# A change to a kernel

A Trainium2 kernel in raw Bass. Each change is traced through the code before it is run; then its result is given, and at the end why.

## The inputs

From the reference program:

~~~python
D_MODEL = 1024
BATCH = 1
SEQ = 128
DEPTH = 2
DEC_BATCH = 1
DEC_SEQ = 512
PAST_LEN = 128
GRID_W = 64
HY_W = 256
HY_ORDER = 2
N_BANDS = 8
POS_EMB = 1 + 2 * N_BANDS
FILT_HID = 64
N_HEADS = 8
Q_LORA = 256
KV_LORA = 128
NOPE_DIM = 64
ROPE_DIM = 32
V_DIM = 64
ROPE_BASE = 10000.0
Q_BLOCK = 128
FN_GROUPS = 4
FN_GROUP_W = 64
FN_W = FN_GROUPS * FN_GROUP_W
N_BRANCH = 3
D_FF = 2816
EPS = 1e-6
IN_COLS = 3 * HY_W + Q_LORA + KV_LORA + ROPE_DIM + FN_W + N_BRANCH * D_MODEL
kernel_name = 'hybrid_hyena_mla_fnet_diffusion_step'
_drawn_inputs = setup_inputs
def setup_inputs(seed: int = 0) -> dict:
    key = jax.random.key(seed)
    ks = jax.random.split(key, 32)
    f32 = jnp.float32
    def nrm(k, shape, scale=1.0):
        return jax.random.normal(k, shape, f32) * scale
    D = D_MODEL
    return {
        'x_prompt': nrm(ks[0], (BATCH, SEQ, D)),
        'x_sample': nrm(ks[1], (DEC_BATCH, DEC_SEQ, D)),
        'cache_ckv': nrm(ks[2], (DEC_BATCH, DEPTH, PAST_LEN, KV_LORA)),
        'cache_krope': nrm(ks[3], (DEC_BATCH, DEPTH, PAST_LEN, ROPE_DIM)),
        'c': nrm(ks[4], (DEC_BATCH, D)),
        'c_ctx': nrm(ks[5], (D,)),
        'w_ada': nrm(ks[6], (DEPTH, D, 9 * D), 0.5 * D ** -0.5),
        'b_ada': nrm(ks[7], (DEPTH, 9 * D), 0.01),
        'norm_g': 1.0 + nrm(ks[8], (DEPTH, 3, D), 0.05),
        'w_ffn_up': nrm(ks[9], (DEPTH, 2, D, 2 * D_FF), D ** -0.5),
        'w_ffn_down': nrm(ks[10], (DEPTH, 2, D_FF, D), D_FF ** -0.5),
        'w_in': nrm(ks[11], (DEPTH, D, IN_COLS), D ** -0.5),
        'hy_conv_w': nrm(ks[12], (DEPTH, 3, 3 * HY_W), 3 ** -0.5),
        'hy_conv_b': nrm(ks[13], (DEPTH, 3 * HY_W), 0.01),
        'hy_filt_w1': nrm(ks[14], (DEPTH, POS_EMB, FILT_HID), POS_EMB ** -0.5),
        'hy_filt_b1': nrm(ks[15], (DEPTH, FILT_HID), 0.1),
        'hy_filt_w2': nrm(ks[16], (DEPTH, FILT_HID, FILT_HID), FILT_HID ** -0.5),
        'hy_filt_b2': nrm(ks[17], (DEPTH, FILT_HID), 0.1),
        'hy_filt_w3': nrm(ks[18], (DEPTH, FILT_HID, 2 * HY_ORDER * HY_W), FILT_HID ** -0.5),
        'hy_skip': nrm(ks[19], (DEPTH, HY_ORDER, HY_W), 0.5),
        'w_hy_out': nrm(ks[20], (DEPTH, HY_W, D), HY_W ** -0.5),
        'q_norm_g': 1.0 + nrm(ks[21], (DEPTH, Q_LORA), 0.05),
        'w_qb': nrm(ks[22], (DEPTH, Q_LORA, N_HEADS * (NOPE_DIM + ROPE_DIM)), Q_LORA ** -0.5),
        'kv_norm_g': 1.0 + nrm(ks[23], (DEPTH, KV_LORA), 0.05),
        'w_kvb': nrm(ks[24], (DEPTH, KV_LORA, N_HEADS * (NOPE_DIM + V_DIM)), KV_LORA ** -0.5),
        'w_mla_o': nrm(ks[25], (DEPTH, N_HEADS * V_DIM, D), (N_HEADS * V_DIM) ** -0.5),
        'w_fnet': nrm(ks[26], (DEPTH, FN_W, D), FN_W ** -0.5),
        'w_out': nrm(ks[27], (DEPTH, D, D), D ** -0.5),
        'final_g': 1.0 + nrm(ks[28], (D,), 0.05),
    }
def setup_inputs(seed=0):
    import zlib
    import numpy as np
    out = dict(_drawn_inputs(seed))
    spreads = {}
    factors = {'cache_ckv': 8.0,
     'cache_krope': 8.0,
     'b_ada': 3.813,
     'hy_conv_b': 23.735,
     'hy_filt_b1': 6.957,
     'hy_filt_b2': 5.897,
     'q_norm_g': 8.0}
    for name, (base, spread) in spreads.items():
        noise = np.random.default_rng([zlib.crc32(name.encode()), seed]).standard_normal(out[name].shape)
        drawn = base * np.exp(spread * noise) if base else spread * noise
        out[name] = __import__('jax').numpy.asarray(drawn.astype(out[name].dtype))
    for name, factor in factors.items():
        out[name] = (out[name] * factor).astype(out[name].dtype)
    return out
~~~

## The kernel

This version passes the check below. Parts that the changes do not touch are left out, as marked.

~~~python
import math
from contextlib import ExitStack
from itertools import accumulate
import numpy as np
import concourse.bass as bass
import concourse.mybir as mybir
F32 = mybir.dt.float32
F32R = mybir.dt.float32r
ALU = mybir.AluOpType
ACT = mybir.ActivationFunctionType
AX = mybir.AxisListType
P = 128
D = 1024
KT = D // P
TL, TC = 512, 128
T = TL + TC
TH = T // 2
# ... lines 18 to 40 left out
ADA_TILES = 72
# ... lines 42 to 47 left out
NCST = _at
SM_C, SM_S, SM_CI, SM_SI, SM_BD, SM_FC, SM_FS, NSM = 0, 128, 256, 384, 512, 768, 896, 1024
HALVES = [[(0, TH, 0)], [(TH, TL, 0), (TL, T, 1)]]
TOKEN_COLS = [(0, 0), (P, 0), (TH - P, TH - 2 * P)]
# ... lines 52 to 64 left out
ROUNDED = list(accumulate(kind != "kept" for kind in KINDS))
LOW_POOL = list(accumulate(kind == "table" for kind in KINDS))
LOW_ARRIVED = [16 * sum(KINDS[q] == "kept" for q in range(p % SLOTS, p + 1, SLOTS)) for p in range(len(KINDS))]
# ... lines 68 to 73 stand in the diff
def walk(n, first=False, last=False):
    steps = [(i, j) for i in range(n) for j in range(2)]
    if first:
# ... lines 77 to 82 left out
def head_order():
# ... lines 84 to 98 left out
    done, first, fills, out, busy = {}, {}, 0, [], []
    for at, (what, n) in enumerate(order):
# ... lines 101 to 121 left out
    for at, (what, n) in enumerate(order):
# ... lines 123 to 136 left out
class Due:
    def __init__(self, start=()):
        self.n = dict(start)
    def __call__(self, sem, k=1):
        self.n[sem.name] = self.n.get(sem.name, 0) + k
        return self.n[sem.name]
# ... lines 143 to 149 stand in the diff
            return ctx.enter_context(nc.semaphore(name))
        base = (nc.sbuf_base + 63) // 64 * 64
        def place(at, *specs):
            out = []
            for name, shape, dt in specs:
                out.append(nc.alloc_sbuf_tensor_at(name, shape, dt, offset=at))
                at += 4 * int(np.prod(shape[1:]))
                at = (at + 31) // 32 * 32
            return out, at
        (h, raw, whi), at = place(base, ("h", [P, KT, T], F32), ("raw", [P, SLOTS, PANEL], F32), ("whi", [P, SLOTS, PANEL], F32R))
        (wlo,), _ = place(base + 4 * KT * T, ("wlo", [P, SLOTS, PANEL], F32R))
        SM0 = at
        (smh, sml, cs_t, pr, ada, gm), at = place(
            at, ("small_hi", [P, NSM], F32R), ("small_lo", [P, NSM], F32R), ("constants", [P, NCST], F32),
            ("params", [P, NPAR], F32), ("ada_t", [P, DEPTH * ADA_TILES, 2], F32), ("norm_scale", [P, 24, 2], F32))
# ... lines 165 to 170 stand in the diff
        (nh, nl), at = place(N0, ("n_hi", [P, KT, T], F32R), ("n_lo", [P, KT, T], F32R))
        W0 = at
        (sg, hf, acc, sq, tn, cb, adaw), end1 = place(
# ... lines 174 to 180 stand in the diff
        UP = T + 4
        (upad,), H0 = place(wt, ("conv_pad", [P, 2, UP], F32))
        (ft,), end2 = place(H0, ("features", [P, T], F32))
        (hid2,), _ = place(H0, ("filter_hidden", [P, T], F32))
# ... lines 185 to 188 left out
        (fnh,), _ = place(X0, ("fnet_in_hi", [P, 2, T], F32R))
        (fah, fal), _ = place(N0, ("fnet_mid_hi", [P, 5, 512], F32R), ("fnet_mid_lo", [P, 5, 512], F32R))
        (fnl,), _ = place(XL, ("fnet_in_lo", [P, 2, T], F32R))
        (mz, mz2), _ = place(X0 + 6 * XT, ("sin_h", [P, T], F32), ("sin_z", [P, T], F32))
        (mk, mr), _ = place(XL + 6 * XT, ("sin_k", [P, T], F32), ("sin_r", [P, T], F32))
        (ab,), _ = place(X0 + 6 * XT, ("abs_taps", [P, 5, HYW], F32))
        (sd,), _ = place(XL + 6 * XT, ("taps", [P, 2, 2 * HYW], F32))
        (asd,), _ = place(X0 + 2 * XT, ("taps_abs", [P, 2, 2 * HYW], F32))
        (fh0, fl0), _ = place(base, ("filter0_hi", [P, 5, 2 * HYW], F32R), ("filter0_lo", [P, 5, 2 * HYW], F32R))
        (fh1, fl1, fq0, fq1), _ = place(
            N0, ("filter1_hi", [P, 5, 2 * HYW], F32R), ("filter1_lo", [P, 5, 2 * HYW], F32R),
            ("filter0_freq", [P, 5, 2 * HYW], F32), ("filter1_freq", [P, 5, 2 * HYW], F32))
        fhs, fls, fqs = (fh0, fh1), (fl0, fl1), (fq0, fq1)
        (uh, ul, art), _ = place(base, ("u_hi", [P, 5, HYW], F32R), ("u_lo", [P, 5, HYW], F32R), ("att_scaled", [P, 3, T], F32))
        (yh,), _ = place(X0 + 2 * XT, ("spec_hi", [P, 10, HYW], F32R))
        (yl,), _ = place(XL + 2 * XT, ("spec_lo", [P, 10, HYW], F32R))
        (asq_q,), _ = place(X0 + 6 * XT, ("att_sq_q", [P, 2, T], F32))
        (asq_kv,), _ = place(XL + 6 * XT, ("att_sq_kv", [P, T], F32))
        (kro, krt0), _ = place(XL, ("k_roped", [P, T], F32), ("k_rope_tmp", [P, TL], F32))
        (pth, ptl), _ = place(base, ("probs_t_hi", [P, 5, TL], F32R), ("probs_t_lo", [P, 5, TL], F32R))
        (vh, vl, krt), _ = place(SM0, ("v_hi", [P, KEYS], F32R), ("v_lo", [P, KEYS], F32R), ("q_rope_tmp", [P, TL], F32))
# ... lines 210 to 212 left out
        (qh,), _ = place(X0 + 6 * XT, ("q_hi", [P, 2, T], F32R))
        (ql,), _ = place(XL + 6 * XT, ("q_lo", [P, 2, T], F32R))
        (gs0, gs1), _ = place(X0, ("gate_out0", [P, T], F32), ("gate_out1", [P, T], F32))
        (gs2, pch, pcl), _ = place(XL, ("gate_out2", [P, T], F32), ("ctx_probs_hi", [P, TC], F32R), ("ctx_probs_lo", [P, TC], F32R))
# ... lines 217 to 219 left out
        (gb, yc, prod), _ = place(W0, ("gates", [P, 3, 3, T], F32), ("mixed", [P, 2, T], F32), ("branch", [P, T], F32))
        tps = ctx.enter_context(nc.psum_tensor("tile_psum", [P, 2, 2, 512], F32))
        mps = ctx.enter_context(nc.psum_tensor("misc_psum", [P, 2, 2, 512], F32))
# ... lines 223 to 226 left out
        def cst(name):
            return cs_t[:, CST[name][0]:CST[name][1]]
# ... lines 229 to 231 left out
        ident, ones, eps = cst("ident"), cst("ones"), cst("eps")
        scaled = [tn[:, b // 2, b % 2 * TH:(b % 2 + 1) * TH] for b in range(4)]
        sq_half = [sq[:, b * TH:(b + 1) * TH] for b in range(2)]
# ... lines 235 to 245 stand in the diff
        tile_free = [sem(f"tile_free{s}") for s in range(2)]
        misc_done = [sem(f"misc_done{s}") for s in range(2)]
        misc_free = [sem(f"misc_free{s}") for s in range(2)]
        dve_own = sem("dve_own")
        consts_in, small_in, par_in = sem("constants_in"), sem("small_in"), sem("params_in")
        x_in, c_in, feat_in = sem("x_in"), sem("c_in"), sem("features_in")
        small_hi, small_split = sem("small_hi"), sem("small_split")
        silu_out, c_kept, c_back = sem("silu_c_out"), sem("c_kept"), sem("c_back")
        sin_in, sin_out = sem("sin_in"), sem("sin_out")
        sq_out, sq_used, sum_ready = sem("squares_out"), sem("squares_used"), sem("sq_sum_ready")
        sums_done, rms_out, inv_ready = sem("token_sums_done"), sem("rms_out"), sem("inv_rms_ready")
# ... lines 257 to 266 left out
        conv_in, conv_used, v_ready = sem("conv_in"), sem("conv_used"), sem("v_ready")
# ... lines 268 to 296 left out
            def tile(self):
                s, self.tiles = self.tiles % 2, self.tiles + 1
                return Slot(s, tile_done[s], tile_free[s], self.due)
            def misc(self):
                s, self.miscs = self.miscs % 2, self.miscs + 1
                return Slot(s, misc_done[s], misc_free[s], self.due)
        block = ctx.enter_context(nc.Block())
        @block.tensor
        def _(pe):
# ... lines 306 to 335 left out
            def tile():
                return taken(slots.tile()).s
            def taken(slot):
                pe.wait_ge(slot.free, slot.reusable_at)
                return slot
            def misc_slot():
                return taken(slots.misc())
            def misc():
                return misc_slot().s
            def all_read(frees):
                for f in frees:
                    pe.wait_ge(f, due.now(f) + 1)
            def xs_of(hi, lo, k):
                return [(hi[:, k, j * TH:(j + 1) * TH], lo[:, k, j * TH:(j + 1) * TH]) for j in range(2)]
            def gemm(p, b0, hi, lo, k0, n, each=None, low=False):
# ... lines 351 to 362 left out
                ins.then_inc(t.done, 1)
# ... lines 364 to 372 left out
            def coming(sem, n):
                now = due.now(sem)
                due(sem, n)
                return lambda k: (sem, now + (k + 1))
            held, norms_open = {}, {}
            def pair(i, j, n, hi, lo, each=None, mid=None):
# ... lines 379 to 396 left out
                ins.then_inc(t.done, 1)
                if j == 1:
                    freed[p] = (t.done, t.done_at)
            def token_sums(j):
                norms_open[j] = m = taken(slots.misc())
                pe.wait_ge(sum_ready, due(sum_ready))
                for c, (a, _) in enumerate(TOKEN_COLS):
                    ins = pe.matmul(mps[:, m.s, 0, 2 * c:2 * c + 2], acc[:, j * TH + a:j * TH + a + P], ones[:, 0:2], start=True, stop=True)
                ins.then_inc(sums_done, 1)
            def spread(j):
# ... lines 407 to 411 left out
                ins.then_inc(m.done, 1)
            def from_norm():
                now = due.now(n_ready)
# ... lines 415 to 422 left out
            def end(steps, n, hi, lo):
                for i, j in steps[-6:]:
                    early = (i, j) == (1, 1)
# ... lines 426 to 428 left out
            def ffn(opened=False):
                coming_n = from_norm()
                for c, n in enumerate(CHUNKS):
                    steps = walk(n, first=c == 0)
                    now = due.now(hid_ready)
# ... lines 434 to 439 left out
                    for i, j in down[:2] if c == 2 else down:
                        pair(i, j, n, xh, xl, (lambda k: (hid_ready, now + steps.index((k, j)) + 1)) if i == 0 else None)
                    if c == 2:
                        end(down, n, xh, xl)
            def transposes(src, tiles):
                m = misc()
                for c in range(2):
# ... lines 447 to 454 stand in the diff
                def filter_mlp(w, src, kk, mm=FHID):
                    m = misc()
                    for j in range(2):
                        ins = pe.matmul(mps[0:mm, m, j, 0:TH], w[0:kk, :], src[0:kk, j * TH:(j + 1) * TH],
# ... lines 459 to 503 left out
                def to_channels(w_of, small_at, each=None):
                    ts = [taken(slots.tile()), taken(slots.tile())]
                    for part in range(2):
# ... lines 507 to 519 left out
                        for c in range(2):
# ... lines 521 to 523 left out
                            if part == 1:
                                ins.then_inc(ts[c].done, 1)
# ... lines 526 to 630 left out
                for what, n in HEAD_ORDER:
                    h_, qt = n // 5, n % 5
                    s = panel0 + n // 2 * 4
                    if what == "Q":
# ... lines 635 to 641 left out
                        ins.then_inc(t.done, 1)
                    elif what == "K":
                        keys[n] = m = taken(slots.misc())
                        ks = [slice(0, KEYS // 2), slice(KEYS // 2, KEYS)]
                        mm3([mps[:, m.s, j, 0:KEYS // 2] for j in range(2)], blk(s, 4 + n % 2),
                            [(ckh[:, j], ckl[:, j]) for j in ks], True, True).then_inc(m.done, 1)
                    elif what == "V":
# ... lines 649 to 654 left out
                        ins.then_inc(m.done, 1)
                        freed[s] = (m.done, m.done_at)
                    elif what == "S":
                        if qt == 0:
                            pe.wait_ge(keys[h_].free, keys[h_].free_at)
# ... lines 660 to 669 left out
                    elif what == "T":
# ... lines 671 to 674 left out
                        ins.then_inc(t.done, 1)
                    elif what == "P":
                        for t in (turned, vals):
                            pe.wait_ge(t.free, t.free_at)
# ... lines 679 to 683 left out
                        mm3([tps[:, t.s, 1, 0:TC]], (vh[:, TL:T], vl[:, TL:T]), [(pch[:, :], pcl[:, :])], True, True)\
                            .then_inc(t.done, 1)
# ... lines 686 to 701 left out
                ffn()
            token_sums(1)
            spread(1)
# ... lines 705 to 724 stand in the diff
                s, cols = p % SLOTS, WIDTH.get(KINDS[p], PANEL)
                if p >= SLOTS:
                    sp.wait_ge(*freed[p - SLOTS])
                    if KINDS[p - SLOTS] == "table":
                        sp.wait_ge(table_kept[TABLE_OF[p - SLOTS]], 32)
                if KINDS[p] == "kept":
                    sp.wait_ge(table_kept[TABLE_OF[p]], 32)
                    sp.dma_start(whi[:, s, :].bitcast(F32), t_keep[TABLE_OF[p], 0]).then_inc(loaded[s], 16)
                    sp.dma_start(wlo[:, s, :].bitcast(F32), t_keep[TABLE_OF[p], 1]).then_inc(low_loaded[s], 16)
                else:
                    sp.dma_start(raw[:, s, 0:cols], src).then_inc(loaded[s], 16)
                if p >= 2:
                    ada_load(ADA_STEP[p - 2])
            def ffn(l, f):
                at_up = (l * 2 + f) * HT
                for c, n in enumerate(CHUNKS):
                    for i in range(n):
# ... lines 742 to 755 stand in the diff
                    load(w_mix[l * 6 + i])
                for t in TABLE_ORDER:
                    load(tables[t])
# ... lines 759 to 767 left out
            for j in range(2):
                for k in range(KT):
                    sp.wait_ge(y_ready, j * KT + k + 1)
                    sp.dma_start(y_out[:, k, j * TH:(j + 1) * TH], h[:, k, j * TH:(j + 1) * TH]).then_inc(stored, 16)
            sp.wait_ge(stored, 2 * 16 * KT + DEPTH * 32)
# ... lines 773 to 815 left out
        def _(act):
# ... lines 817 to 819 left out
            def round_panel():
                p = at[0]
                at[0] += 1
                if p < len(KINDS) and KINDS[p] != "kept":
                    r, cols = p % SLOTS, WIDTH.get(KINDS[p], PANEL)
                    act.wait_ge(loaded[r], 16 * (p // SLOTS + 1))
                    act.activation(whi[:, r, 0:cols], raw[:, r, 0:cols], ACT.Copy).then_inc(hi_ready, 1)
            def seen(slot):
                act.wait_ge(slot.done, slot.done_at)
                return slot
            def tile():
                return seen(slots.tile())
            def misc():
                return seen(slots.misc())
            def tile2(t, g=False):
                return tps[:, t.s, :, 0:TH]
            def square(m, t=None):
                if t is not None:
                    act.wait_ge(t.free, t.free_at)
                act.activation(sq[:, :], h[:, m, :], ACT.Square).then_inc(sq_out, 1)
            def root(out, width, m, ready):
                act.activation(halves(out), mps[:, m.s, :, 0:TH], ACT.Sqrt, bias=eps, scale=1.0 / width).then_inc(ready, 1)
            hi_made = [0]
            def token_root(j):
                slots.misc()
                act.wait_ge(sums_done, due(sums_done))
                m = (slots.miscs - 1) % 2
                act.activation(rs[:, 3 * j:3 * j + 3], mps[:, m, 0, 0:6:2], ACT.Sqrt, bias=eps, scale=1.0 / D).then_inc(rms_out, 1)
            def norm_hi(layer, i, j, ks):
                for k in ks:
                    act.wait_ge(t_ready, due(t_ready))
                    src = scaled[hi_made[0] % 4]
                    hi_made[0] += 1
                    for a, b, g in HALVES[j]:
                        ins = act.activation(nh[:, k, a:b], src[:, a - j * TH:b - j * TH], ACT.Identity,
                                             bias=ada[:, layer * ADA_TILES + 24 * i + k, g:g + 1])
                    ins.then_inc(hi_out, 1)
                    due(n_ready)
# ... lines 858 to 864 stand in the diff
            def into_h():
                for i, j in walk(4):
                    slots.tile()
                    if j == 0:
                        round_panel()
# ... lines 870 to 888 left out
            def ffn(norm, last):
                for c, n in enumerate(CHUNKS):
                    for i, j in walk(n, first=c == 0):
                        t = tile()
                        tok = slice(j * TH, (j + 1) * TH)
                        act.activation(sg[:, i % 2, tok], tps[:, t.s, 0, 0:TH], ACT.Silu).then_inc(sg_out, 1)
                        act.wait_ge(t.free, t.free_at)
# ... lines 896 to 898 left out
                        if c == 0 and (i, j) == (0, 0):
                            norm_hi(*norm, 1, range(4))
                        if c == 0 and (i, j) == (1, 0):
                            norm_hi(*norm, 1, range(4, KT))
                    if c == 2:
                        into_h_last(*last)
                    else:
# ... lines 906 to 937 stand in the diff
                    t = tile()
                    for c in range(2):
                        split_hi(fnh[:, c, j * TH:(j + 1) * TH], tps[:, t.s, c, 0:TH])
# ... lines 941 to 970 left out
                act.wait_ge(n_ready, due.now(n_ready))
                act.dma_start(ft[:, :], feats).then_inc(feat_in, 16)
# ... lines 973 to 1001 left out
                act.activation(halves(krr[FHID:P, :]), tps[FHID:P, t.s, :, 0:TH], ACT.Copy).then_inc(t.free, 1)
# ... lines 1003 to 1006 left out
                act.wait_ge(t.free, t.free_at)
                act.dma_start(krope_out[l], krr[FHID:FHID + ROPE, TL:T]).then_inc(stored, 16)
                act.wait_ge(n_spilled, due(n_spilled, 32))
                def filter_(o, f):
                    m = misc()
                    act.activation(fqs[o][:, f, :], mps[:, m.s, 0, :], ACT.Copy).then_inc(m.free, 1)
                def turn(o, t):
                    if (o, t) == (1, 0):
                        act.wait_ge(fn_lo[0].free, fn_lo[0].free_at)
# ... lines 1016 to 1028 left out
                def squares():
                    act.wait_ge(norm_slot[0].free, norm_slot[0].free_at)
# ... lines 1031 to 1033 left out
                    act.activation(asq_kv[:, :], kvr[:, :], ACT.Square).then_inc(asq_ready, 1)
# ... lines 1035 to 1055 left out
                def inverse(o):
# ... lines 1057 to 1066 left out
                    act.dma_start(ckv_out[l], art[:, 2, TL:T]).then_inc(stored, 16)
# ... lines 1068 to 1090 left out
                def gate_job(q):
# ... lines 1092 to 1096 left out
                    act.activation(gate_out[q // 2 % 3][:, q % 2 * TH:(q % 2 + 1) * TH], tps[:, 1, q % 2, 0:TH], ACT.Copy).then_inc(fill_free, 1)
                for what, n in HEAD_ORDER:
                    h_, qt = n // 5, n % 5
                    if what == "Q":
# ... lines 1101 to 1103 left out
                        act.activation(qf[R, TL:T], tps[R, t.s, 1, TL - TH:TH], ACT.Copy).then_inc(q_copy, 1)
# ... lines 1105 to 1148 left out
                if l + 1 < DEPTH:
                    act.dma_start(pr[:, :], par[l + 1]).then_inc(par_in, 16)
                into_h_last(l, 2)
                ffn((l, 2), (l + 1, 0))
            act.wait_ge(c_kept, 16)
        @block.vector
# ... lines 1155 to 1161 stand in the diff
                if p < len(KINDS) and KINDS[p] not in ("table", "kept"):
                    r, cols = p % SLOTS, WIDTH.get(KINDS[p], PANEL)
                    dve.wait_ge(hi_ready, ROUNDED[p])
                    dve.tensor_tensor(wlo[:, r, 0:cols], raw[:, r, 0:cols], whi[:, r, 0:cols].bitcast(F32), ALU.subtract)\
                        .then_inc(lo_dve, 1)
            def own(ins):
                ins.then_inc(dve_own, 1)
                dve.wait_ge(dve_own, due(dve_own))
            def seen(slot):
                dve.wait_ge(slot.done, slot.done_at)
                return slot
            def tile():
                return seen(slots.tile())
            def misc():
                return seen(slots.misc())
# ... lines 1177 to 1182 left out
            def add_square():
                dve.wait_ge(sq_out, due(sq_out))
                dve.tensor_tensor(acc[:, :], acc[:, :], sq[:, :], ALU.add).then_inc(sq_used, 1)
                dve.wait_ge(sq_used, due(sq_used))
            norm_made = []
            def open_norm(j):
                m = slots.misc()
                dve.wait_ge(rms_out, due(rms_out))
                dve.reciprocal(rr[:, 3 * j:3 * j + 3], rs[:, 3 * j:3 * j + 3]).then_inc(inv_ready, 1)
                due(inv_ready)
                return m
            def normalise(layer, i, j, m, ks):
                def scale(k):
                    if len(norm_made) >= 4:
                        dve.wait_ge(n_ready, norm_made[-4])
                    norm_made.append(due(n_ready))
                    out = scaled[(len(norm_made) - 1) % 4]
                    for a, b, g in HALVES[j]:
                        at = slice(a - j * TH, b - j * TH)
                        ins = dve.scalar_tensor_tensor(out=out[:, at], in0=h[:, k, a:b], scalar=gm[:, 8 * i + k, g:g + 1],
                                                       in1=mps[:, m.s, 1, at], op0=ALU.mult, op1=ALU.mult)
                    ins.then_inc(t_ready, 1)
                    return out, due(t_ready)
                if ks[0] == 0:
                    seen(m)
                coming = [scale(ks[0])]
                for k in ks:
                    if k != ks[-1]:
                        coming.append(scale(k + 1))
                    t, made = coming.pop(0)
                    dve.wait_ge(t_ready, made)
                    if k + 1 == KT:
                        dve.sem_inc(m.free, 1)
                    dve.wait_ge(hi_out, due(hi_out))
                    for a, b, g in HALVES[j]:
                        ins = dve.scalar_tensor_tensor(out=nl[:, k, a:b], in0=t[:, a - j * TH:b - j * TH],
                                                       scalar=ada[:, layer * ADA_TILES + 24 * i + k, g:g + 1],
                                                       in1=nh[:, k, a:b].bitcast(F32), op0=ALU.add, op1=ALU.subtract)
                    ins.then_inc(n_ready, 1)
            def finish(j, m):
                seen(m)
                fg = cst("final_g")
                for k in range(KT):
                    hs = h[:, k, j * TH:(j + 1) * TH]
                    dve.scalar_tensor_tensor(out=hs, in0=hs, scalar=fg[:, k:k + 1], in1=mps[:, m.s, 1, 0:TH],
                                             op0=ALU.mult, op1=ALU.mult).then_inc(y_ready, 1)
            def ada_tiles(n):
                for _ in range(n):
                    t = tiles_done[0]
# ... lines 1232 to 1244 stand in the diff
                                             accum_out=ada[:, t, 1:2]).then_inc(ada_used, 1)
            def section(layer, j):
                sec = slice(layer * ADA_TILES + 8 * j, layer * ADA_TILES + 8 * j + 8)
                b_ada = cst("b_ada")[:, sec].unsqueeze(2).broadcast_to([P, 8, 2])
                dve.wait_ge(ada_used, sec.stop)
                own(dve.tensor_tensor(ada[:, sec, :], ada[:, sec, :], b_ada, ALU.add))
# ... lines 1251 to 1257 left out
            def ada_step(n):
                for _ in range(n):
                    ada_tiles(1)
                    if tiles_done[0] % 8 == 0 and tiles_done[0] > made[0]:
                        made[0] = tiles_done[0]
                        section((made[0] - 1) // ADA_TILES, (made[0] - 1) % ADA_TILES // 8)
            def sum_squares(i, j):
# ... lines 1265 to 1271 left out
                ins.then_inc(sq_used, 1)
                dve.wait_ge(sq_used, due(sq_used))
                if i == 3:
                    dve.sem_inc(sum_ready, 1)
            def update(section, i, j):
# ... lines 1277 to 1284 left out
                dve.wait_ge(t.free, t.free_at)
# ... lines 1286 to 1291 left out
            def into_h_last(section, plan, layer, norm):
# ... lines 1293 to 1306 left out
                m0 = open_norm(0)
# ... lines 1308 to 1323 left out
            def ffn(f, norm, m1, last):
                plan = ADA_PLAN[f]
                for c, n in enumerate(CHUNKS):
                    for i, j in walk(n, first=c == 0):
# ... lines 1328 to 1330 left out
                        dve.tensor_tensor(hf[:, i % 2, tok], sg[:, i % 2, tok], tps[:, t.s, 1, 0:TH], ALU.mult).then_inc(t.free, 1)
                        dve.wait_ge(t.free, t.free_at)
# ... lines 1333 to 1340 left out
                        if c == 0 and (i, j) == (1, 0):
                            normalise(*norm, 1, m1, range(4, KT))
                    if c == 2:
                        m1 = into_h_last(2 if f == 0 else 8, plan[n:], *last)
                    else:
                        into_h(2 if f == 0 else 8, plan[n:])
                    plan = plan[n + 4:]
# ... lines 1348 to 1370 stand in the diff
                def fnet_lo(j):
                    t = tile()
                    tok = slice(j * TH, (j + 1) * TH)
                    dve.wait_ge(op_hi, due(op_hi, 2))
                    for c in range(2):
                        ins = dve.tensor_tensor(fnl[:, c, tok], tps[:, t.s, c, 0:TH], fnh[:, c, tok].bitcast(F32), ALU.subtract)
# ... lines 1377 to 1388 left out
                def mlp(n):
# ... lines 1390 to 1392 left out
                    dve.tensor_scalar(halves(mz2[F, :]), mps[F, m.s, :, 0:TH], bias[F, :], None, ALU.add).then_inc(m.free, 1)
                    dve.wait_ge(m.free, m.free_at)
# ... lines 1395 to 1403 left out
                for c in range(6):
                    if c == 0:
                        dve.wait_ge(conv_in, due(conv_in, 4))
                        dve.wait_ge(t10.free, t10.free_at)
                        dve.wait_ge(t11.free, t11.free_at)
                    elif c > 1:
# ... lines 1410 to 1413 left out
                        dve.wait_ge(t.free, t.free_at)
# ... lines 1415 to 1433 left out
                dve.sem_inc(v_ready, 1)
                dve.sem_inc(v_ready, 1)
# ... lines 1436 to 1449 left out
                def taps(o, t):
# ... lines 1451 to 1454 left out
                    dve.tensor_tensor(both.rearrange("p (a c) -> p a c", a=2), mps[:, m.s, 0, :].rearrange("p (a c) -> p a c", a=2),
                                      decay[:, t * HYW:(t + 1) * HYW].unsqueeze(1).broadcast_to([P, 2, HYW]), ALU.mult).then_inc(taps_ready, 1)
                    dve.wait_ge(taps_ready, due(taps_ready))
                    dve.sem_inc(m.free, 1)
# ... lines 1459 to 1462 left out
                def norms(o):
                    m = misc()
                    iv = inv[:, 4 * o:4 * o + 4]
                    dve.tensor_scalar(iv, mps[:, m.s, 0, 0:8:2], EPS, None, ALU.add).then_inc(m.free, 1)
                    dve.wait_ge(m.free, m.free_at)
# ... lines 1468 to 1503 left out
                        dve.tensor_tensor(ckl[:, T:KEYS], prm("ckv"), ckh[:, T:KEYS].bitcast(F32), ALU.subtract).then_inc(low_split, 1)
# ... lines 1505 to 1566 left out
                for what, n in HEAD_ORDER:
# ... lines 1568 to 1596 left out
                    elif what == "N":
                        m = scored[n]
                        w = TL + PAST if qt < 4 else TC
                        dve.wait_ge(m.free, m.free_at)
                        own(dve.reciprocal(stat[:, c:c + 1], stat[:, 6 + c:7 + c]))
                        p = probs(n)[:, 0:w]
                        dve.tensor_scalar(p, p, stat[:, c:c + 1], None, ALU.mult).then_inc(prob_ready, 1)
# ... lines 1604 to 1614 left out
                dve.sem_inc(heads_done, 1)
                for m in range(KT):
                    dve.wait_ge(gate_on, due(gate_on))
                    y = yc[:, m % 2, :]
                    for at_b, (b, _, _) in enumerate(PROJECTIONS):
# ... lines 1620 to 1623 left out
                        dve.wait_ge(t.free, t.free_at)
                        if at_b == 1:
                            own(dve.tensor_tensor(y, y, prod[:, :], ALU.add))
                    dve.sem_inc(y_used, 1)
                    dve.tensor_tensor(y, y, prod[:, :], ALU.add).then_inc(y_done, 1)
# ... lines 1629 to 1633 left out
                m1 = into_h_last(5, [0] * 4, l, 2)
                m1 = ffn(1, (l, 2), m1, (l + 1, 0))
            finish(1, m1)
def transform_tables():
# ... lines 1638 to 1647 left out
    tables = np.stack([panel(m) for m in (c, s, c.T / TL, s.T / TL, fc, -fs)])
# ... lines 1649 to 1653 left out
    small = np.concatenate([cc, cs, cc.T / TC, cs.T / TC] + bd + [gc, -gs], axis=1)
# ... lines 1655 to 1664 left out
def constants():
    cst = np.zeros((P, NCST), np.float32)
# ... lines 1667 to 1682 left out
    feats = np.zeros((P, T), np.float32)
# ... lines 1684 to 1689 left out
    return np.concatenate(bs, axis=1)
def feature_major(a):
    return np.ascontiguousarray(a.T.reshape(-1, P, a.shape[0]).transpose(1, 0, 2))
def lay_out(inp):
# ... lines 1694 to 1699 stand in the diff
    for n in CHUNKS:
        d = inp["w_ffn_down"][:, :, at * P:(at + n) * P].reshape(DEPTH, 2, n, P, 4, 2, P)
        down.append(d.transpose(0, 1, 4, 3, 5, 2, 6).reshape(DEPTH, 2, 4, P, 2 * n * P))
        at += n
    w_down8 = np.stack(down[:2], axis=2).reshape(DEPTH * 2 * 8, P, PANEL)
    w_down6 = down[2].reshape(DEPTH * 2 * 4, P, 2 * 6 * P)
    w_mix, w_qkv, w_gate, w_proj, w_out, par = [], [], [], [], [], []
# ... lines 1707 to 1748 left out
    cv = np.stack([inp["c"][0], inp["c_ctx"]], axis=0)
    tables, small = transform_tables()
    cst, feats = constants()
    for k in range(KT):
        cst[:, CST["final_g"][0] + k] = inp["final_g"][k * P:(k + 1) * P]
    cst[:, CST["b_ada"][0]:CST["b_ada"][1]] = inp["b_ada"].reshape(DEPTH * ADA_TILES, P).T
# ... lines 1755 to 1768 stand in the diff
    arrays = lay_out({k: np.asarray(v) for k, v in inputs.items()})
    nc = _bacc.Bacc("TRN2", target_bir_lowering=False, num_devices=1)
    build(nc, arrays)
    r = _run(nc, [{f"in_{n}": v for n, v in arrays.items()}], core_ids=[0]).results[0]
    y = r["out_y"].transpose(1, 0, 2).reshape(D, T).T
    ckv, krope = r["out_ckv"].transpose(0, 2, 1), r["out_krope"].transpose(0, 2, 1)
    return (np.ascontiguousarray(y[None, TL:]), np.ascontiguousarray(y[None, :TL]), np.ascontiguousarray(ckv[None]),
            np.ascontiguousarray(krope[None]))
~~~

## The check

Each version is built for the chip and then run in the instruction-level simulator with its race detector on. The run must end, and the outputs must be finite and agree with the reference within bounds. A version can fail by a data race, a semaphore race, a deadlock, NaN or inf, wrong values, a read of memory that it has not written, or a refusal by the build. The simulator fills memory that was never written with NaN and refuses most reads of bytes that still belong to an earlier tile.

## Change 1, to the kernel above

~~~diff
--- before.py
+++ after.py
@@ -68,6 +68,7 @@
 FIRST_PROJ = LAYER_KINDS.index("proj")
 WIDTH = {"heads": 7 * P, "down6": 12 * P}
 ADA_EARLY = 16
+ADA_FIRST = [8 * part + k for k in range(KT) for part in range(2)]
 ADA_PLAN = [[0, 0, 2, 2, 1, 1, 1, 1] + [1] * 4 + [2] * 8 + [2, 2, 1, 1] + [2] * 6 + [1, 1, 0, 0],
             [0, 0, 2, 2, 1, 1, 1, 1] + [0] * 4 + [1] * 8 + [0] * 4 + [1] * 6 + [1, 1, 0, 0]]
 ADA_STEP = (ADA_PLAN[0] + [0] * (len(LAYER_KINDS) - 2 * len(FFN_KINDS)) + ADA_PLAN[1]) * DEPTH
@@ -143,7 +144,7 @@
     def now(self, sem):
         return self(sem, 0)
 def program(nc, x, w_ada, w_up, w_down, w_mix, w_qkv, w_gate, w_proj, w_out, tables, small, cst_in, cvec, feats, par,
-            y_out, ckv_out, krope_out):
+            w_first, c_cols, y_out, ckv_out, krope_out):
     ctx = ExitStack()
     with ctx:
         def sem(name):
@@ -165,6 +166,7 @@
         (stat, rs, rr, lrs, lrr, inv), at = place(
             at, ("softmax_stats", [P, 16], F32), ("rms", [P, 8], F32), ("inv_rms", [P, 8], F32),
             ("low_rms", [P, 16], F32), ("low_inv_rms", [P, 16], F32), ("inv_l1", [P, 8], F32))
+        ccs = lrs
         X0 = at
         (xh, xl), at = place(X0, ("x_hi", [P, 8, T], F32R), ("x_lo", [P, 8, T], F32R))
         N0 = at
@@ -174,7 +176,8 @@
             W0, ("gate_act", [P, 2, T], F32), ("hidden", [P, 2, T], F32), ("sq_sum", [P, T], F32),
             ("squares", [P, T], F32), ("scaled", [P, 2, T], F32), ("c_rows", [P, 2, D], F32), ("w_ada", [P, 2, D], F32))
         (early,), _ = place(X0, ("w_ada_early", [P, 10, D], F32))
-        (smraw,), _ = place(N0, ("small_raw", [P, NSM], F32))
+        (sq8, early2), _ = place(N0, ("x_squares", [P, KT, T], F32), ("w_ada_early2", [P, 5, D], F32))
+        (smraw,), _ = place(W0, ("small_raw", [P, NSM], F32))
         (qa, kvr, krr), A0 = place(W0, ("q_low", [P, 2, T], F32), ("kv_low", [P, T], F32), ("k_rope_h2", [P, T], F32))
         (qnh, qnl), _ = place(W0, ("qn_hi", [P, 2, T], F32R), ("qn_lo", [P, 2, T], F32R))
         (hyx,), wt = place(A0, ("hyena_x", [P, 6, T], F32))
@@ -235,11 +238,14 @@
         junk = tn[:, :, :].rearrange("p a t -> p (a t)")[:, 0:D]
         def probs(n):
             return prm("w3", 0, T) if n % 3 == 2 else pm[:, n % 3, :]
+        def first_tile(n):
+            return early[:, n % 15, :] if n % 15 < 10 else early2[:, n - 10, :]
         def smat(ap, at, n=P):
             return ap[:, at:at + n]
         loaded, low_loaded = [sem(f"panel_loaded{s}") for s in range(SLOTS)], [sem(f"panel_low_loaded{s}") for s in range(SLOTS)]
         hi_ready, lo_dve, lo_pool = sem("panel_hi_ready"), sem("panel_lo_dve"), sem("panel_lo_pool")
-        early_in = [sem(f"ada_early_in{k}") for k in range(10)]
+        early_in, first_used = [sem(f"ada_early_in{k}") for k in range(ADA_EARLY)], sem("ada_first_used")
+        cols_in, cols_ready, x_squared = sem("c_cols_in"), sem("c_cols_ready"), sem("x_squared")
         ada_in, ada_used = [sem(f"ada_in{k}") for k in range(2)], sem("ada_used")
         ada_half = sem("ada_half_done")
         tile_done = [sem(f"tile_done{s}") for s in range(2)]
@@ -447,8 +453,24 @@
                     ins = pe.transpose(mps[:, m, 0, c * P:(c + 1) * P], src[:, 4 + c, tiles * P:(tiles + 1) * P], ident)
                 ins.then_inc(misc_done[m], 1)
             pe.wait_ge(consts_in, due(consts_in, 16))
-            token_sums(0)
-            token_sums(1)
+            pe.wait_ge(x_squared, KT)
+            for j in range(2):
+                norms_open[j] = m = taken(slots.misc())
+                for c, (a, _) in enumerate(TOKEN_COLS):
+                    for k in range(KT):
+                        ins = pe.matmul(mps[:, m.s, 0, 2 * c:2 * c + 2], sq8[:, k, j * TH + a:j * TH + a + P], ones[:, 0:2],
+                                        start=k == 0, stop=k == KT - 1)
+                ins.then_inc(sums_done, 1)
+            pe.wait_ge(cols_ready, due(cols_ready))
+            t = taken(slots.tile())
+            for n, tile_ in enumerate(ADA_FIRST):
+                pe.wait_ge(early_in[n], 16)
+                for k in range(KT):
+                    ins = pe.matmul(tps[:, t.s, 0, 2 * tile_:2 * tile_ + 2], first_tile(n)[:, k * P:(k + 1) * P],
+                                    ccs[:, 2 * k:2 * k + 2], start=k == 0, stop=k == KT - 1)
+                if n == 0:
+                    ins.then_inc(first_used, 1)
+            ins.then_inc(t.done, 1)
             spread(0)
             spread(1)
             for l in range(DEPTH):
@@ -705,20 +727,15 @@
         @block.sync
         def _(sp):
             due = Due()
-            at, tiles_in = [0], [0]
+            at, tiles_in = [0], [ADA_EARLY]
             def ada_load(n):
                 for _ in range(n):
                     t = tiles_in[0]
                     if t == DEPTH * ADA_TILES:
                         return
                     tiles_in[0] += 1
-                    if t < ADA_EARLY:
-                        if t >= 10:
-                            sp.wait_ge(ada_used, t - 9)
-                        sp.dma_start(early[:, t % 10, :], w_ada[t]).then_inc(early_in[t % 10], 16)
-                    else:
-                        sp.wait_ge(ada_used, t - 1)
-                        sp.dma_start(adaw[:, t % 2, :], w_ada[t]).then_inc(ada_in[t % 2], 16)
+                    sp.wait_ge(ada_used, t - 1 if t > ADA_EARLY else t)
+                    sp.dma_start(adaw[:, t % 2, :], w_ada[t]).then_inc(ada_in[t % 2], 16)
             def load(src):
                 p = at[0]
                 at[0] += 1
@@ -742,14 +759,17 @@
                         load(w_up[at_up + i])
                         if f == 1 and c == 0 and i == 0:
                             sp.wait_ge(y_done, KT * (l + 1))
+                            sp.wait_ge(c_kept, 16)
                             sp.dma_start(cb[:, :, :], c_keep).then_inc(c_back, 16)
                     at_up += n
                     wd = w_down[0] if n == 8 else w_down[1]
                     row = (l * 2 + f) * 8 + 4 * c if n == 8 else (l * 2 + f) * 4
                     for i in range(4):
                         load(wd[row + i])
-            ada_load(ADA_EARLY)
-            sp.wait_ge(c_kept, 16)
+            for n in range(ADA_EARLY):
+                if n == 15:
+                    sp.wait_ge(first_used, 1)
+                sp.dma_start(first_tile(n), w_first[n]).then_inc(early_in[n], 16)
             for l in range(DEPTH):
                 ffn(l, 0)
                 for i in range(6):
@@ -858,7 +878,8 @@
             def squares_of(i, j):
                 t = slots.tile()
                 act.wait_ge(t.free, t.free_at)
-                act.wait_ge(sq_used, due.now(sq_used))
+                if due.now(sq_used):
+                    act.wait_ge(sq_used, due.now(sq_used))
                 for m in range(2):
                     act.activation(sq_half[m], h[:, 2 * i + m, j * TH:(j + 1) * TH], ACT.Square).then_inc(sq_out, 1)
                 due(sq_used)
@@ -906,32 +927,36 @@
                         into_h()
             def split_hi(out, src, ready=op_hi):
                 act.activation(out, src, ACT.Copy).then_inc(ready, 1)
+            act.dma_start(ccs[:, :], c_cols).then_inc(cols_in, 16)
+            act.dma_start(h[:, :, :], x).then_inc(x_in, 16)
+            act.dma_start(cs_t[:, :], cst_in).then_inc(consts_in, 16)
+            act.wait_ge(cols_in, due(cols_in, 16))
+            act.activation(ccs[:, :], ccs[:, :], ACT.Silu).then_inc(cols_ready, 1)
+            act.wait_ge(x_in, due(x_in, 16))
+            for m in range(KT):
+                act.activation(sq8[:, m, :], h[:, m, :], ACT.Square).then_inc(x_squared, 1)
+            act.wait_ge(consts_in, due(consts_in, 16))
+            token_root(0)
+            token_root(1)
+            act.wait_ge(early_in[ADA_EARLY - 1], 16)
             act.dma_start(cb[:, :, :], cvec.partition_broadcast(P)).then_inc(c_in, 16)
-            act.dma_start(cs_t[:, :], cst_in).then_inc(consts_in, 16)
-            act.dma_start(h[:, :, :], x).then_inc(x_in, 16)
             act.dma_start(smraw[:, :], small).then_inc(small_in, 16)
             act.dma_start(pr[:, :], par[0]).then_inc(par_in, 16)
+            round_panel()
+            slots.tile()
+            norm_hi(0, 0, 0, range(4))
+            round_panel()
+            norm_hi(0, 0, 0, range(4, KT))
             act.wait_ge(c_in, due(c_in, 16))
             act.activation(cb[:, :, :], cb[:, :, :], ACT.Silu).then_inc(silu_out, 1)
             act.wait_ge(silu_out, due(silu_out))
             act.dma_start(c_keep, cb[:, :, :]).then_inc(c_kept, 16)
-            act.wait_ge(x_in, due(x_in, 16))
-            for m in range(KT):
-                if m:
-                    act.wait_ge(sq_used, due(sq_used))
-                square(m)
-            due(sq_used)
             act.wait_ge(small_in, due(small_in, 16))
             split_hi(smh[:, :], smraw[:, :], small_hi)
             act.wait_ge(small_hi, due(small_hi))
             act.wait_ge(small_split, due(small_split))
             act.dma_start(sm_keep[0], smh[:, :].bitcast(F32)).then_inc(small_kept, 16)
             act.dma_start(sm_keep[1], sml[:, :].bitcast(F32)).then_inc(small_kept, 16)
-            round_panel()
-            token_root(0)
-            token_root(1)
-            round_panel()
-            norm_hi(0, 0, 0, range(KT))
             for l in range(DEPTH):
                 ffn((l, 0), (l, 1))
                 def fnet_hi(j):
@@ -1155,7 +1180,7 @@
         def _(dve):
             due = Due()
             slots = Slots(due)
-            at, tiles_done, made = [0], [0], [0]
+            at, tiles_done, made = [0], [ADA_EARLY], [ADA_EARLY]
             def split_panel():
                 p = at[0]
                 at[0] += 1
@@ -1232,13 +1257,12 @@
                     if t == DEPTH * ADA_TILES:
                         return
                     tiles_done[0] += 1
-                    if t < ADA_EARLY:
-                        w, arrived = early[:, t % 10, :], early_in[t % 10]
+                    w, arrived = adaw[:, t % 2, :], ada_in[t % 2]
+                    dve.wait_ge(arrived, due(arrived, 16))
+                    if t == ADA_EARLY:
+                        dve.wait_ge(silu_out, due(silu_out))
                     else:
-                        w, arrived = adaw[:, t % 2, :], ada_in[t % 2]
-                    dve.wait_ge(arrived, due(arrived, 16))
-                    if t:
-                        dve.wait_ge(ada_half, t)
+                        dve.wait_ge(ada_half, t - ADA_EARLY)
                     dve.scalar_tensor_tensor(out=junk, in0=w, scalar=1.0, in1=cb[:, 0, :], op0=ALU.mult, op1=ALU.mult,
                                              accum_out=ada[:, t, 0:1]).then_inc(ada_half, 1)
                     dve.scalar_tensor_tensor(out=w, in0=w, scalar=1.0, in1=cb[:, 1, :], op0=ALU.mult, op1=ALU.mult,
@@ -1348,23 +1372,23 @@
                 return m1
             for f in tile_free + misc_free + [q_split]:
                 dve.sem_inc(f, 1)
-            own(dve.memset(acc[:, :], 0.0))
-            dve.wait_ge(silu_out, due(silu_out))
-            dve.wait_ge(consts_in, due(consts_in, 16))
-            ada_step(6)
-            for m in range(KT):
-                add_square()
-                ada_step(1)
-            dve.sem_inc(sum_ready, 1)
-            dve.sem_inc(sum_ready, 1)
-            ada_step(ADA_EARLY - 6 - KT)
+            m0, m1 = open_norm(0), open_norm(1)
+            t = tile()
+            b_first = cst("b_ada")[:, 0:ADA_EARLY].unsqueeze(2).broadcast_to([P, ADA_EARLY, 2])
+            dve.tensor_tensor(ada[:, 0:ADA_EARLY, :], tps[:, t.s, 0, 0:2 * ADA_EARLY].rearrange("p (a b) -> p a b", b=2), b_first, ALU.add)\
+                .then_inc(t.free, 1)
+            dve.wait_ge(t.free, t.free_at)
+            first_g = cst("norm_g")[:, 0:8].unsqueeze(2).broadcast_to([P, 8, 2])
+            own(dve.scalar_tensor_tensor(out=gm[:, 0:8, :], in0=ada[:, 8:16, :], scalar=1.0, in1=first_g, op0=ALU.add, op1=ALU.mult))
+            for _ in range(ADA_EARLY):
+                dve.sem_inc(ada_used, 1)
+            normalise(0, 0, 0, m0, range(4))
+            split_panel()
+            normalise(0, 0, 0, m0, range(4, KT))
+            split_panel()
             dve.wait_ge(small_hi, due(small_hi))
             dve.tensor_tensor(sml[:, :], smraw[:, :], smh[:, :].bitcast(F32), ALU.subtract).then_inc(small_split, 1)
             dve.wait_ge(small_split, due(small_split))
-            split_panel()
-            m0, m1 = open_norm(0), open_norm(1)
-            split_panel()
-            normalise(0, 0, 0, m0, range(KT))
             for l in range(DEPTH):
                 m1 = ffn(0, (l, 0), m1, (l, 1))
                 dve.wait_ge(par_in, due(par_in, 16))
@@ -1694,6 +1718,7 @@
     f = np.float32
     swap = np.concatenate([np.arange(8, 16), np.arange(8), np.arange(24, 32), np.arange(16, 24)])
     w_ada = inp["w_ada"].reshape(DEPTH, D, ADA_TILES, P).transpose(0, 2, 3, 1).reshape(DEPTH * ADA_TILES, P, D)
+    w_first = inp["w_ada"][0].reshape(KT, P, ADA_TILES, P).transpose(2, 1, 0, 3)[ADA_FIRST].reshape(ADA_EARLY, P, D)
     up = inp["w_ffn_up"].reshape(DEPTH, 2, KT, P, 2, HT, P)
     w_up = up.transpose(0, 1, 5, 3, 4, 2, 6).reshape(DEPTH * 2 * HT, P, PANEL)
     down, at = [], 0
@@ -1755,14 +1780,14 @@
     cst[:, CST["norm_g"][0]:CST["norm_g"][1]] = inp["norm_g"].reshape(DEPTH * 24, P).T
     out = dict(x=feature_major(x), w_ada=w_ada, w_up=w_up, w_down8=w_down8, w_down6=w_down6, w_mix=np.stack(w_mix),
                w_qkv=np.stack(w_qkv), w_gate=np.stack(w_gate), w_proj=np.stack(w_proj), w_out=np.stack(w_out), tables=tables, small=small, cst=cst,
-               cvec=cv, feats=feats, par=np.stack(par))
+               cvec=cv, feats=feats, par=np.stack(par), w_first=w_first, c_cols=cv.reshape(2, KT, P).transpose(2, 1, 0).reshape(P, 2 * KT))
     return {k: np.ascontiguousarray(v, dtype=f) for k, v in out.items()}
 OUTS = [("y", (P, KT, T)), ("ckv", (DEPTH, P, TC)), ("krope", (DEPTH, ROPE, TC))]
 def build(nc, arrays):
     a = {n: nc.dram_tensor(f"in_{n}", v.shape, F32, kind="ExternalInput").ap() for n, v in arrays.items()}
     o = {n: nc.dram_tensor(f"out_{n}", s, F32, kind="ExternalOutput").ap() for n, s in OUTS}
     program(nc, a["x"], a["w_ada"], a["w_up"], (a["w_down8"], a["w_down6"]), a["w_mix"], a["w_qkv"], a["w_gate"],
-            a["w_proj"], a["w_out"], a["tables"], a["small"], a["cst"], a["cvec"], a["feats"], a["par"], o["y"], o["ckv"], o["krope"])
+            a["w_proj"], a["w_out"], a["tables"], a["small"], a["cst"], a["cvec"], a["feats"], a["par"], a["w_first"], a["c_cols"], o["y"], o["ckv"], o["krope"])
 def kernel(**inputs):
     import concourse.bacc as _bacc
     from concourse.bass_utils import run_bass_kernel_spmd as _run
~~~

### Trace

1. Diff inventory.
 - `ADA_FIRST` is a list of 16 tile indices. `program` gains `w_first` and `c_cols`.
 - `ccs = lrs`; `sq8` and `early2` sit at N0; `smraw` moves to W0; `first_tile(n)` is new.
 - Semaphores: 16 `early_in`, plus `first_used`, `cols_in`, `cols_ready` and `x_squared`.
 - PE: new token sums from `sq8`, and 16 tiles of matmuls into one `tps` slot.
 - SP: `ada_load` starts at 16, the early loads are rewritten, and the `c_kept` wait moves.
 - ACT: guard in `squares_of`, new prologue order, one extra `slots.tile()`.
 - DVE: counters start at 16, `silu_out` is waited for at t=16, new prologue.
 - Host: `w_first` and `c_cols` layouts.

2. Space. `early` is 10*4096 = 40960 bytes, exactly `xh`+`xl` (2*20480). `sq8` is 8*640*4 = 20480, exactly `nh`. `early2` is 5*4096 = 20480, exactly `nl`. `smraw` is 4096 inside `sg` (5120). `ccs` needs 16 columns and `lrs` has 16. Nothing grows.

3. Host layout. `w_ada[0]` reshaped to (k,p,t,c) and transposed (2,1,0,3) is (t,p,k,c), so columns `k*P:(k+1)*P` of a tile are rows p of chunk k against 128 outputs. `c_cols` is (p,k,b), column 2k+b, matching `ccs[:, 2*k:2*k+2]`. The product puts output c on partitions and b in the column. b=0 is `c`, as `cb[:, 0]` was. `ADA_FIRST` = 0,8,1,9,...,7,15; output columns are 2*tile, 0 to 31, read back as (a b) with b=2. Consistent.

4. PSUM groups. Does one tile's `start` spoil another? The Trainium skill's page "PSUM — Partial Sum Buffer" says a first matmul clears written-bits over the bank, not data. Each group of eight runs k=0..7 before the next starts, so finished columns keep their data. The token sums also finish each c before the next. The operands are F32 SBUF on TensorE, as `acc` and `ones` already were.

5. Early buffer reuse. n=0..9 use `early[0..9]`, n=10..14 use `early2[0..4]`, and n=15 uses `early[0]`. SP at n=15 waits `first_used` 1, which PE raises on the eighth matmul of n=0. PE then waits `early_in[15]`. Each load has its own semaphore, so no count is shared.

6. Overlays. ACT's `norm_hi` writes `nh` over `sq8`; PE's reads end at `sums_done`, and both counts are waited for in `token_root(0)` and `(1)`. DVE writes `nl` over `early2` only after `t = tile()` has seen the last matmul. `xh`/`xl` are filled later, behind the same chain. `smraw` is read by ACT and DVE; ACT waits `small_split` before `ffn` writes `sg`. Closed.

7. Startup cycle? PE waits `x_squared` 8 (ACT after `x_in`), `consts_in`, and misc free 1 (DVE's opening `sem_inc`). ACT's roots need `sums_done`; DVE's `open_norm` needs `rms_out`. PE then waits `cols_ready`, already raised by ACT, and tile free 1. ACT waits `early_in[15]`, which needs only PE's n=0. PE's `spread` follows DVE's reciprocals. No cycle.

8. Panels. ACT does round 0, norm 0..3, round 1, norm 4..7; DVE does scale and low 0..3, split 0, 4..7, split 1. In the second call `ks[0]` is 4, so `seen` is skipped, and m was seen already. At k=7 m is freed once. `hi_ready` and `hi_out` arrive in matching order. SP loads panels 0 and 1 with no wait on `ada_used`.

9. DVE's ada assembly. DVE does not wait `consts_in` or `x_in`, but `rms_out` comes from ACT after both. The addition reads `tps` and increments `t.free`, then waits for it. `gm` is formed from `ada[:, 8:16]` through `own`. ACT reads `ada` as bias after `t_ready`, which is later. Section 0 as shift and 8..15 as scale match `24 * i + k` and `gm[:, 8*i+k]` at i=0.

10. Counts. `ada_used` receives 16 `sem_inc`s after `own`. SP at t=16 and at t=17 waits 16; t=18 waits 17, which means t=16 is finished with buffer 0. `ada_half`: t=16 waits `silu_out` instead, t=17 waits 1, and t=143 waits 127. `section` first runs at `tiles_done` 24 and waits 24. `ada_in[0]` starts at 16. All agree.

11. Squares. The removed prologue had 8 `sq_out`/`sq_used` pairs and two `sum_ready`; both sides lose them. ACT's first `squares_of` has due 0 and skips the wait, and no earlier reader of `sq` exists now. Later calls wait the real count. The removed memset of `acc` served `add_square`; `sum_squares`' body is left out, but it already had to begin a fresh sum at every later norm.

12. Slot parity. PE, ACT and DVE each take one extra tile, so the rotation shifts by one. Does any code name a slot? `gate_job` reads `tps[:, 1, q % 2, 0:TH]` with its own `fill_free`. The lines that choose the head slots and that guard the first fill are left out. Ordinary `tile()` rotation in the heads would use both slots and clash with such fills at either parity, so a mechanism apart from plain parity is likely. `all_read` waits on the running count, independent of parity. This stays unproven.

13. The `c_kept` wait. Formerly SP waited for it before the first panel, so everything later followed the DMA's read of `cb`. Now SP waits only at f=1, before reloading `cb` from `c_keep`; the DRAM write-then-read is ordered. What of the SBUF read? `cb` spans W0+20480..28672. `hyx` spans W0+10240..25600, so its rows 4 and 5 overlap `cb`. Those writes come in layer 0's mixing, before f=1, and no printed wait on `c_kept` precedes them.

14. Is that read otherwise ordered? ACT issues the two `sm_keep` DMAs and later `ft` behind it on the same queue. The Trainium skill's page "DMA: Bandwidth & Descriptors" says that within one queue of one DMA engine a later descriptor's completion means earlier ones have finished reading, while completion is not FIFO per issuing engine. The hazard is only a read followed by an overwrite. A whole FFN lies between, so the value is safe in practice. A strict detector that demands the semaphore could still report it.

15. Weighing. Layouts, counts, overlays and startup order all close. The riskiest new access is DVE's `nl` over `early2`, closed by `t = tile()`. Two doubts remain: the late `c_kept` wait against `hyx` over `cb`, the stronger one and a data race if reported, and the slot shift against the fixed slot 1. Neither is certain on the printed lines. The forecast leans to a pass.

Verdict before the run: it passes the check (chance of passing: 63 in 100).

### Result

The version failed with a data race.

~~~text
RaceCondition: Single-core race (core 0)
WRITE(conv_pad_86) without proper synchronization with prior op READ(c_rows_74) that updates c_kept to 16, but this WRITE only waited on c_kept >= 0. The prior op is SDMA packets on HWDGE queue of Activation (qActDynamicHW) engines 0,1,2,3,4,5,6,7,8,9,10,11,12,13,14,15 (#6 on engine 0).
Prior Instruction I-23931 : ACT DMACopy wait:S[silu_c_out]>=1 out=[dt.float32@c_keep_set:[[2048, 128], [1, 2048]]] in=[dt.float32@c_rows_74_set:[[2048, 128], [1, 2048]]] queue=qActDynamicHW mode=Copy oob_is_err=True cce_op=AluOpType.bypass single_packet=False ant_dge_precooked=True  update:S[c_kept]+=16
Current Instruction I-24275 : ACT Activation wait:S[tile_done0]>=36 out=[dt.float32@conv_pad_86_set+1:[[1288, 128], [1, 320]]] in=[dt.float32@tile_psum_set:[[2048, 128], [1, 320]], 0, 1, 0] func=ActivationFunctionType.Copy  update:S[conv_in]++1
~~~

## Trying a fix

Step 13 found this fault, but step 14 excused it. `conv_pad`, `upad` at W0+25600..30752, is also laid over `cb`, W0+20480..28672. ACT's write I-24275 counted `c_kept` as 0, so ACT needs the completion itself before layer 0, which also covers `hyx`.

~~~diff
--- before.py
+++ after.py
@@ -958,4 +958,5 @@
             act.dma_start(sm_keep[0], smh[:, :].bitcast(F32)).then_inc(small_kept, 16)
             act.dma_start(sm_keep[1], sml[:, :].bitcast(F32)).then_inc(small_kept, 16)
+            act.wait_ge(c_kept, 16)
             for l in range(DEPTH):
                 ffn((l, 0), (l, 1))
~~~

ACT now sees `c_kept` at 16 before its first `sg_out`, so its write of `conv_pad` and every later write that follows from ACT's signals come after the DMA's read of `cb`. The DMA waits only for `silu_out`, so no cycle arises, and no count or space changes. The remaining risk is a second fault behind this one: the shifted tile rotation against the fixed slot 1 in `gate_job`, whose guards are left out. Chance of passing: 77 in 100.

The patched version passed the check.

The run confirms that ACT's wait before the layer loop closes the reported race; the patched version was not run on a chip. It cures the fault and keeps the change. It gives up the overlap of the `c_keep` copy with ACT's first FFN. "ACT needs the completion itself" is false: before change 1, SP's wait before its loop ordered the write. The lines that write `conv_pad` and `hyx` are left out: the message shows one write of `conv_pad`, and that the writes of `hyx` follow ACT's signals rests on the patched version passing. Right after `ffn((l, 0), (l, 1))` is likely another place.

## Why change 1 failed

The deciding rule is the checker's, shown by the message: an overwrite must be ordered after the DMA's read of its source, here by its completion semaphore `c_kept`. A wait on the completion of a later DMA in the same rings would order it too. Before change 1, SP's wait stood before every panel load, and each panel's `loaded` increment carried that order through ACT's rounding to the mixing.

On a chip, a whole FFN lies between, so harm looks unlikely. The DMA page gives the completion semaphore as the ordering an author has, and no printed wait on a later DMA of that queue closes the gap; chip harm is unclear and not run.

The trace in hindsight. Step 13 found the missing wait, but named only `hyx` rows 4 and 5 as the overlap. The same sums of `place`, with `UP = T + 4`, put the start of `conv_pad` inside `c_rows` too.

Step 14 went wrong. It called the value "safe in practice" because an FFN intervenes, while the check asks for order, not elapsed time. Its queue argument needs a wait on a later DMA's completion, in the same ring on each engine used, ordered before the write, and it showed none. Step 15 wrote that the overlays "all close", which is false for `hyx` and `conv_pad` over `cb`. It then called the race uncertain, although the removed SP line was the only printed `c_kept` wait upstream of layer 0's mixing.

Step 12's slot-shift doubt is no fault under the check: the patched version keeps the extra tile and passes.

To carry over. When a wait on the semaphore of an outgoing DMA on an HWDGE queue is moved later, list every buffer overlaid on the DMA's source and find, for each write by a compute instruction that can now come before that wait, a semaphore chain back to the DMA's completion, or to that of a later DMA in the same rings; elapsed work in between does not count as order.
